# A change to a kernel

A Trainium2 kernel in raw Bass for eight cores. Each change is traced through the code before it is run; then its result is given, and at the end why.

## The inputs

From the reference program:

~~~python
D_MODEL = 1024
BATCH = 8
SEQ = 4096
DEPTH = 1
Q_BLOCK = 128
SB_HEAD_DIM = 64
SB_HEADS = D_MODEL // 128
SB_WIDTH = SB_HEADS * SB_HEAD_DIM
SSM_WIDTH = D_MODEL // 2
SSM_GROUP = 16
SSM_GROUPS = SSM_WIDTH // SSM_GROUP
SSM_STATE = 64
N_MEM = 256
XA_HEADS = 4
XA_HEAD_DIM = D_MODEL // XA_HEADS
D_FF = 11 * D_MODEL // 4
CONV_WIDTH = 3
RMS_EPS = 1e-6
IN_WIDTH = 3 * SB_WIDTH + SSM_WIDTH + 2 * D_MODEL
def setup_inputs(seed: int = 0) -> dict:
    key = jax.random.key(seed)
    ks = jax.random.split(key, 32)
    L, D, G, P, C = DEPTH, D_MODEL, SSM_GROUPS, SSM_STATE, SSM_GROUP
    gain = lambda k: 1.0 + _normal(k, (L, D), 0.05)
    return {
        "x": _normal(ks[0], (BATCH, SEQ, D), 1.0),
        "mem": _normal(ks[1], (BATCH, N_MEM, D), 1.0),
        "norm_mix_pre": gain(ks[2]),
        "norm_mix_post": gain(ks[3]),
        "w_in": _normal(ks[4], (L, D, IN_WIDTH), D ** -0.5),
        "b_gate": _normal(ks[5], (L, 2 * D), 0.01),
        "ssm_a_re": -0.5 + _normal(ks[6], (L, G, P), 0.01),
        "ssm_a_im": jnp.pi * jnp.arange(P, dtype=jnp.float32)[None, None, :] + _normal(ks[7], (L, G, P), 0.01),
        "ssm_log_dt": jax.random.uniform(ks[8], (L, G), jnp.float32, math.log(1e-3), math.log(1e-1)),
        "ssm_b_re": _normal(ks[9], (L, G, P, C), (2 * C) ** -0.5),
        "ssm_b_im": _normal(ks[10], (L, G, P, C), (2 * C) ** -0.5),
        "ssm_c_re": _normal(ks[11], (L, G, C, P), (2 * P) ** -0.5),
        "ssm_c_im": _normal(ks[12], (L, G, C, P), (2 * P) ** -0.5),
        "ssm_d": _normal(ks[13], (L, SSM_WIDTH), 1.0),
        "ssm_w_glu": _normal(ks[14], (L, SSM_WIDTH, SSM_WIDTH), SSM_WIDTH ** -0.5),
        "ssm_b_glu": _normal(ks[15], (L, SSM_WIDTH), 0.01),
        "w_branch_attn": _normal(ks[16], (L, SB_WIDTH, D), SB_WIDTH ** -0.5),
        "w_branch_ssm": _normal(ks[17], (L, SSM_WIDTH, D), SSM_WIDTH ** -0.5),
        "w_out": _normal(ks[18], (L, D, D), D ** -0.5),
        "norm_xa_pre": gain(ks[19]),
        "norm_xa_post": gain(ks[20]),
        "norm_mem": gain(ks[21]),
        "xa_wq": _normal(ks[22], (L, D, D), D ** -0.5),
        "xa_wk": _normal(ks[23], (L, D, D), D ** -0.5),
        "xa_wv": _normal(ks[24], (L, D, D), D ** -0.5),
        "xa_wo": _normal(ks[25], (L, D, D), D ** -0.5),
        "norm_ffn_pre": gain(ks[26]),
        "norm_ffn_post": gain(ks[27]),
        "ffn_w_up": _normal(ks[28], (L, D, 2 * D_FF), D ** -0.5),
        "ffn_conv_w": _normal(ks[29], (L, CONV_WIDTH, 2 * D_FF), CONV_WIDTH ** -0.5),
        "ffn_conv_b": _normal(ks[30], (L, 2 * D_FF), 0.01),
        "ffn_w_down": _normal(ks[31], (L, D_FF, D), D_FF ** -0.5),
    }
~~~

## The kernel

This version passes the check below. Parts that the changes do not touch are left out, as marked.

~~~python
import contextlib
import numpy as np
import concourse.bass as bass
import concourse.mybir as mybir
from concourse.bass_utils import run_bass_kernel_spmd
F32 = mybir.dt.float32
BF16 = mybir.dt.bfloat16
I32 = mybir.dt.int32
AF = mybir.ActivationFunctionType
ALU = mybir.AluOpType
AX = mybir.AxisListType
S = 4096
D = 1024
TT = 512
NT = S // TT
DFF = 2816
NMEM = 256
EPS = 1e-6
TWO_PI = 6.283185307179586
NP = 16
SC = 1.0 / 16.0
KB = 1024
class Marks:
    def __init__(self, nc, stack, known):
        self.nc = nc
        self.stack = stack
        self.known = known
        self.sems = {}
        self.count = {}
        self.value = {}
        self.passed = {}
    def sem(self, name):
        if name not in self.sems:
            self.sems[name] = self.stack.enter_context(self.nc.semaphore(name))
            self.count[name] = 0
        return self.sems[name]
    def up(self, *key):
        s = self.sem(key[0])
        self.count[key[0]] += 1
        assert key not in self.value, key
        self.value[key] = self.count[key[0]]
        return s, 1
    def dma(self, *key):
        s = self.sem(key[0])
        self.count[key[0]] += 16
        self.value[key] = self.count[key[0]]
        return s, 16
    def need(self, engine, *keys):
        out = []
        for key in keys:
            if key is None:
                continue
            v = self.known[key] if self.known is not None else 1
            if self.passed.get((engine, key[0]), 0) < v:
                self.passed[(engine, key[0])] = v
                out.append((self.sem(key[0]), v))
        return out
def halves(ap2d):
    n = ap2d.shape[1] // 2
    return [ap2d[:, 0:n], ap2d[:, n:2 * n]]
def attention_steps():
    out = []
    for t in range(NT):
        nkb = 4 * t + 4
        out += [(t, p, kb, nkb - 1 - kb) for p in range(4) for kb in range(nkb - 1, -1, -1)]
    return out
STEPS = attention_steps()
def first_col(t, kb):
    return max(0, 128 * (kb - 4 * t))
class Plan:
    def __init__(self):
        self.order = []
        self.bank = {}
        self.prior = {}
        self.slot = {}
        self.spent = {}
        self.holder = {}
    def banks(self, units, ring):
        n = 0
        for u in units:
            if u[0] == "fill" and (u[1] != "dn" or u[5] == 0):
                key = u[1:5] if u[1] == "dn" else u[1:]
                b = ring[n % len(ring)]
                n += 1
                self.bank[key] = b
                self.prior[key] = self.holder.get(b)
                self.holder[b] = key
# ... lines 88 to 105 left out
    def __init__(self):
        self.at = 0.0
        self.units = []
    def put(self, when, *unit):
        self.units.append((when, len(self.units), unit))
    def fill(self, us, *key, after=0.0):
        self.at = max(self.at, after)
        self.put(self.at, "fill", *key)
        self.at += us
        return self.at
    def sorted(self):
        return [(w, u) for w, _, u in sorted(self.units, key=lambda z: (z[0], z[1]))]
def post_units(L, tag, t, tb, end):
    L.put(end + 2.2, "pl", tag, t, tb)
    L.put(end + 3.2, "pr", tag, t, tb)
    L.put(end + 4.6, "pn", tag, t, tb)
    L.put(end + 6.4, "px", tag, t, tb)
    return end + 7.4
def dense_line(t):
    L = Line()
# ... lines 126 to 173 left out
        L.put(e + 0.1, "th", "x", t, tb)
    ready = e + 1.6
    for n in range(44):
        f, v = n // 2, n % 2
        e = L.fill(8 * mm, "up", t, f, v, after=ready)
        L.put(e + 0.1, "c1", t, n)
        L.put(e + 0.3, "c2", t, n)
        L.put(e + 1.95, "c3", t, n)
        if f % 4 == 3 or f == 21:
            L.put(e + 2.2, "ch", t, v, f // 4)
            if v:
                L.put(e + 1.0, "ge4", t, f // 4)
                for i in range(4 * (f // 4), f + 1):
                    L.put(e + 2.6 + 0.5 * (i % 4), "am", t, i)
# ... lines 188 to 201 left out
def branch_line():
    L = Line()
    step = 13.0
    for i in range(16):
        t, hf = i // 2, i % 2
        b = 8.0 + step * i
        if hf == 0 and t:
            L.put(b - 19.0, "uld", t)
        L.put(b - 4.0, "fill", "V", t, hf, 0)
        L.put(b - 3.9, "fill", "V", t, hf, 1)
        for part in range(3):
            L.put(b + 1.4 * part, "rot", t, hf, part)
            L.put(b + 7.0 + 1.5 * part, "unr", t, hf, part)
        L.put(b + 4.4, "scan", t, hf, 0)
        L.put(b + 5.8, "scan", t, hf, 1)
        for y in range(2):
            L.put(b + 12.2 + 4.2 * y, "fill", "y", t, hf, y)
            L.put(b + 18.0 + 0.1 * y, "gelu", t, hf, y)
        if hf:
            L.put(b + 18.4, "yst", t)
            for co in range(4):
                g = b + 18.15 + (step * (1 + co // 2) + 0.15 * co if t < NT - 1 else 9.0 + 3.6 * co)
                L.put(g, "fill", "glu", t, co)
                L.put(g + 0.05, "gt", t, co)
                L.put(g + 3.4 + (1.4 * (co % 2) if t < NT - 1 else -1.4), "gy", t, co)
            L.put(g + 6.0, "osst", t)
    units = L.sorted()
    cut = 1 + [u for w, u in units].index(("fill", "y", 7, 1, 1))
    begin = units[cut - 1][0]
    tail = [(w - begin, u) for w, u in units[cut:]]
    L.units = [(w, n, u) for n, (w, u) in enumerate(units[:cut])]
    return L, tail
MEM_CHUNKS = [(k, n) for k in ("mk", "mq", "mv") for n in range(8)] + [("mo", h, half) for half in range(2) for h in range(4)]
def chunk_of(key):
    return MEM_CHUNKS.index((key[0], key[1]) if key[0] != "mo" else ("mo", key[1], key[3]))
def last_fill(c):
    k = MEM_CHUNKS[c]
    return k if k[0] != "mo" else ("mo", k[1], 1, k[2])
def memory_units():
    out = [[("fill", "mt", kc), ("mte", kc)] for kc in range(8)]
    fills = [("mk", n) for n in range(8)] + [("mq", n) for n in range(8)] + [("mf", kc, hp) for kc in range(8) for hp in range(2)]
    fills += [("mv", n) for n in range(8)] + [("mo", h, mb, half) for half in range(2) for h in range(4) for mb in range(2)]
    for key in fills:
        units = [("fill",) + key, (key[0] + "e",) + key[1:]]
        if key[0] != "mf" and last_fill(chunk_of(key)) == key:
            c = chunk_of(key)
            units += [("mwc", c + 2)] if c + 2 < 32 else []
            units += [("mwl", c + 6)] if c + 6 < 32 else []
        out.append(units)
    return out
def attention_units(n):
    first, second, third = [], [], []
# ... lines 254 to 269 left out
def merge(line, steps, more=()):
    for w, u in more:
        line.put(w, *u)
    units = line.sorted()
    end = units[-1][0]
    begin = units[0][0]
    att = [a for n in steps for a in attention_units(n)]
    out, k = [], 0
    for w, u in units:
        while k < len(att) and (k + 0.5) * (end - begin) / len(att) <= w - begin:
            out += att[k]
            k += 1
        out.append(u)
    for a in att[k:]:
        out += a
    return out
SPLIT = [62]
# ... lines 287 to 289 left out
MEM_FROM = 100
def make_plan():
    P = Plan()
    first = [("x", 0, 0), ("x", 0, 1), ("wld", 0), ("consts",), ("x", 0, 2), ("x", 0, 3), ("wld", 1), ("n1", 0, 0), ("n1x", 0, 0), ("n1", 0, 1), ("n1x", 0, 1), ("nat",)]
# ... lines 294 to 301 left out
    casts = list(range(N_PIECES))
# ... lines 303 to 307 left out
    for F in range(16 * NT):
# ... lines 309 to 341 left out
                trs.append(("th0", g // 4, g % 4))
        elif trs:
            first.append(trs.pop())
        while setup and spent_on < (F - 9) * SETUP_US / (MEM_FROM - 13):
            spent_on += setup_us(SETUP[setup[0]])
            first.append(("set", setup.pop(0)))
        if F % 12 == 8:
            first.append(("cast", casts.pop(0), ("pe_f", "ip", t, n)))
        if F > MEM_FROM + 1:
            while mem and (n_mem - len(mem)) * (16 * NT - 2 - MEM_FROM) <= n_mem * (F - MEM_FROM - 1):
                first += mem.pop(0)
    first += [("ie", NT - 1, 15), ("st", NT - 1, 3)]
    for m in mem:
        first += m
    P.banks(first[done:], [0, 1, 2, 3, 4, 5, 6, 7])
    line, tail = branch_line()
    second = [("uld", 0), ("meet", "in")] + merge(line, range(0, SPLIT[0]))
    third = []
    for t in range(NT):
        third.append(("begin", t))
        third += merge(dense_line(t), range(SPLIT[t], SPLIT[t + 1]) if t < 7 else [], tail if t == 0 else [])
    paced = []
    for u in second:
        paced.append(u)
        if u[0] == "rot" and u[3] == 2 and (2 * u[1] + u[2]) % 3:
            if 2 * u[1] + u[2] < 14:
                paced.append(("cast", casts.pop(0), ("dve_ssm", "rot") + u[1:3]))
        if u == ("fill", "V", 6, 1, 1):
            paced.append(("prefetch",))
    rest = paced + [("ssm",)]
    for u in third:
        rest.append(u)
    assert not casts, casts
    P.holder = {}
    P.banks(rest, [5, 6, 7])
    rest = first[done:] + rest
    first = first[:done]
    last_use, groups = {}, []
    for i, u in enumerate(rest):
        if u[0] == "fill":
            g = group_of(u[1:])
# ... lines 383 to 388 left out
    begin = {s: rest.index(("prefetch",)) for s in range(3)}
    begin[3] = max(rest.index(("osst", 5)), begin[0])
    begin[4] = max(rest.index(("gy", 6, 3)), begin[0])
    for n, g in enumerate(groups):
        s = n % 5
        before = held[s]
        i = last_use[before] if before else begin[s]
        P.slot[g] = s
        P.spent[g] = rest[i][1:] if before else None
# ... lines 398 to 422 left out
    P.order = first + out
    return P
SETUP = (["zero", "adt", "tc", "lam1", "ang", "tC", "tS"] + ["pow%d" % n for n in range(2, 9)] + ["mu2", "mu3", "rho", "f1", "f2", "Cn", "Bb"]
         + ["Eb%d" % n for n in range(4)] + ["FF0", "FF1", "Tb0", "FF2", "Tb1", "FF3", "Tb2", "FF4", "Tb3", "FF5"] + ["Ea%d" % n for n in range(4)]
         + ["FF6", "Ta0", "FF7", "Ta1", "FF8", "Ta2", "EE0", "Ta3", "EE1", "EE2", "EE3", "G0", "G1", "g0", "G2", "g1", "G3", "g2", "g3", "end", "Cm", "H0", "H1", "H2", "H3"])
def setup_us(name):
    if name in ("FF0", "EE0", "Eb3"):
        return 1.6
    if name[:2] in ("FF", "EE", "Ea", "Eb", "Bb"):
        return 4.2
    return {"tC": 3.4, "tS": 3.4, "ang": 1.3, "rho": 2.2, "Cn": 1.8, "f2": 2.0, "tc": 1.6, "lam1": 1.6, "zero": 2.0, "end": 0.4}.get(name, 2.8 if name[0] == "g" else 1.2)
SETUP_US = sum(setup_us(name) for name in SETUP)
N_SETUP = len(SETUP)
N_PIECES = 1 + 6 + 1 + 8 + 3
def program(nc, st, known):
    M = Marks(nc, st, known)
    up, dma, need = M.up, M.dma, M.need
    P = make_plan()
    order, bank_of, prior, slot_of, spent = P.order, P.bank, P.prior, P.slot, P.spent
    def din(name, shape):
        return nc.dram_tensor(name, list(shape), F32, kind="ExternalInput").ap()
# ... lines 444 to 457 left out
    out_d = nc.dram_tensor("out", [S, D], F32, kind="ExternalOutput").ap()
    def scratch(name, shape):
        return nc.dram_tensor(name, list(shape), BF16, kind="Internal").ap()
# ... lines 461 to 472 left out
    def sb(name, shape, dt):
        return st.enter_context(nc.sbuf_tensor(name, list(shape), dt))
# ... lines 475 to 485 left out
    convw = cols2[:, 0:132].rearrange("p (t c) -> p t c", t=3)
    convb = cols2[:, 132:176]
# ... lines 488 to 509 left out
    ATT = 52 * KB
    REST = 150 * KB
    att_mem = sb("att_mem", [128, ATT // 2], BF16)
    work = sb("work", [128, REST // 2], BF16)
    pp = [st.enter_context(nc.psum_tensor("pp%d" % i, [128, 1024], F32)) for i in range(4)]
    ps = [pp[i // 2][:, 512 * (i % 2):512 * (i % 2) + 512] for i in range(8)]
    def carve(t, off, shape, dt):
        esz = 2 if dt == BF16 else 4
        n = int(np.prod(shape[1:]))
        ap = t[0:shape[0], off // 2:(off + n * esz) // 2]
        if esz == 4:
            ap = ap.bitcast(dt)
        if len(shape) == 3:
            ap = ap.rearrange("p (a b) -> p a b", a=shape[1])
        if len(shape) == 4:
            ap = ap.rearrange("p (a b c) -> p a b c", a=shape[1], b=shape[2])
        return ap
    class Region:
        def __init__(self, t, off, end):
            self.t, self.off, self.end = t, off, end
        def __call__(self, shape, dt):
            esz = 2 if dt == BF16 else 4
            ap = carve(self.t, self.off, shape, dt)
            self.off += (int(np.prod(shape[1:])) * esz + 31) // 32 * 32
            assert self.off <= self.end, (self.off, self.end)
            return ap
# ... lines 536 to 552 left out
    BaR, BaI, BbR, BbI, CaR, CaI, CbRt, CbIt, G0, R0, G1 = [rt([128, NP, 128], BF16) for _ in range(11)]
# ... lines 554 to 557 left out
    FFR = rs1([128, NP, 288], F32); FFI = rs1([128, NP, 288], F32)
    EER = rs1([128, NP, 128], F32); EEIn = rs1([128, NP, 128], F32)
# ... lines 560 to 576 left out
    s_dt, s_th, s_mag, s_u, s_v, s_w, s_c, s_s = [rq([128, NP], F32) for _ in range(8)]
    s_ti = sb("s_ti", [128, NP], I32)[:]
    fR = rq([128, NP], F32); fI = rq([128, NP], F32)
    lamR = rq([128, 9, NP], F32); lamI = rq([128, 9, NP], F32)
    muR = sb("muR", [128, 4, NP], F32)[:]; muI = rq([128, 4, NP], F32)
    r2 = Region(work, 40 * KB, 76 * KB)
    Ub = [r2([128, NP, 128], BF16) for _ in range(2)]
    osb = [r2([128, 4, TT], BF16), carve(work, 24 * KB, [128, 4, TT], BF16)]
    ygT = [r2([128, 4, TT], BF16), carve(work, 32 * KB, [128, 4, TT], BF16)]
    yg = r2([128, NP, 128], BF16)
    A1 = r2([128, 8, 64], F32); A2 = r2([128, 8, 64], F32)
    VtR = r2([128, 8, 64], F32); VtI = r2([128, 8, 64], F32)
    XtR = r2([128, 8, 64], F32); XtI = r2([128, 8, 64], F32)
# ... lines 590 to 610 left out
    cg = [rb([128, 4, TT], F32) for _ in range(2)]
    cv = rb([128, 8, TT], F32)
# ... lines 613 to 623 left out
    PT = [rgx([128, 8, 128], BF16) for _ in range(2)]
# ... lines 625 to 639 left out
    for g_ in range(3):
        r0, r1_ = 1024 * g_, min(1024 * (g_ + 1), DFF)
        pieces.append(("down_%d" % g_, halves(down_d[r0:r1_, :]), halves(wbf["down"][r0:r1_, :])))
    def rows_of(key, k0, k1, c0, c1):
        return wbf[key].rearrange("(kc p) n -> p kc n", p=128)[:, k0:k1, c0:c1]
    def weights_of(g):
        k, *a = g
        if k == "ga":
            return [(rows_of("w_in", 0, 8, 2048 + 512 * a[1], 2560 + 512 * a[1]), "w_in_%d" % (4 + a[1]), 0, 8, 512)]
        if k == "gs":
            return [(rows_of("w_in", 0, 8, 3072 + 512 * a[1], 3584 + 512 * a[1]), "w_in_%d" % (6 + a[1]), 0, 8, 512)]
        if k == "br":
            return [(rows_of(s_, 0, 4, 512 * a[1], 512 * a[1] + 512), s_, 2048 * i, 4, 512) for i, s_ in enumerate(("w_ba", "w_bs"))]
        if k == "wout":
            return [(rows_of("w_out", 0, 8, 512 * a[1], 512 * a[1] + 512), "w_out", 0, 8, 512)]
        if k in ("xq", "xo"):
            return [(rows_of(k, 0, 8, 512 * a[1], 512 * a[1] + 512), None, 0, 8, 512)]
        if k == "up":
            j = a[1]
            return [(rows_of("up", 0, 8, DFF * v + 256 * j, DFF * v + 256 * j + 256), "up_%s%d" % ("gv"[v], j // 3), 2048 * v, 8, 256) for v in range(2)]
        if k == "dn":
            h, kg = a[1:]
            k0, k1 = 8 * kg, min(8 * kg + 8, 22)
            return [(rows_of("down", k0, k1, 512 * h, 512 * h + 512), "down_%d" % kg, 0, k1 - k0, 512)]
        raise ValueError(g)
    def chunk_source(c):
        k, *a = MEM_CHUNKS[c]
        rows = {"mk": wk_d, "mv": wv_d, "mq": wq_d, "mo": wo_d}[k].rearrange("(kc p) n -> p kc n", p=128)
        if k == "mo":
            return rows[:, 2 * a[0]:2 * a[0] + 2, 512 * a[1]:512 * a[1] + 512], 2
        return rows[:, :, 128 * a[0]:128 * a[0] + 128], 8
    def chunk_view(c):
        k = 2 if MEM_CHUNKS[c][0] == "mo" else 8
        return mwb[c % 4].rearrange("p (k n) -> p k n", k=k)
    def wview(g, part=0):
        flat = ring[slot_of[g]].rearrange("p a b -> p (a b)")
        _, _, off, k, n = weights_of(g)[part]
        return flat[:, off:off + k * n].rearrange("p (k n) -> p k n", k=k)
    def landed(g):
        return ("slot%d" % slot_of[g], g, len(weights_of(g)) - 1)
    def freed(key):
        if key is None:
            return []
        k, *a = key
        if k == "tr0":
            return [("dve_th", "0") + tuple(a)]
        if k == "ip":
            return [("act_ip",) + tuple(a)]
        if k == "V":
            return [("dve_ssm", "rot", a[0], a[1])]
        if k == "y":
# ... lines 691 to 713 left out
        raise ValueError(key)
    def bank(*key):
        return ps[bank_of[key]]
    def meeting(engine, eng, name):
        eng.drain().then_inc(*up(engine + "_meet", name))
        return [(e + "_meet", name) for e in ("pe", "act", "dve") if e != engine]
    def pe_program(pe):
        def transposes(o, src, ident):
            for i in range(8):
                mm = pe.transpose(out=o[:, i * 128:(i + 1) * 128], in_=src(i), identity=ident)
            return mm
        def fill(k, a):
# ... lines 726 to 753 left out
                        mm = pe.matmul(o, lhsT=h_[:, kc, i * 128:(i + 1) * 128], rhs=ring[c][:, kc, :], start=(kc == 0), stop=(kc == 7))
                    else:
                        mm = pe.matmul(o, lhsT=ring[c][:, kc, i * 128:(i + 1) * 128], rhs=h_[:, kc, :], start=(kc == 0), stop=(kc == 7))
                mm.then_inc(*done)
            elif k == "V":
                t, hf, im = a
                for w in need("pe", ("u%d" % (t % 2), t, 3)):
                    pe.wait_ge(*w)
                Ta, Tb = (BaI, BbI) if im else (BaR, BbR)
                for j in range(8):
                    q = 8 * hf + j
                    uv = Ub[t % 2][:, q, :].rearrange("p (c h) -> p h c", h=2)
                    pe.matmul(o[:, 64 * j:64 * j + 64], lhsT=Ta[:, q, :], rhs=uv[:, 0, :], start=True, stop=False)
                    mm = pe.matmul(o[:, 64 * j:64 * j + 64], lhsT=Tb[:, q, :], rhs=uv[:, 1, :], start=False, stop=True)
                mm.then_inc(*done)
            elif k == "y":
                t, hf, y = a
                for w in need("pe", ("dve_ssm", "xs", t, hf)):
                    pe.wait_ge(*w)
                for j in range(4):
                    q = 8 * hf + 4 * y + j
                    oq = o[:, 128 * j:128 * j + 128]
                    ov = oq.rearrange("p (c h) -> p h c", h=2)
                    uv = Ub[t % 2][:, q, :].rearrange("p (c h) -> p h c", h=2)
                    xr, xi = XsR[:, 4 * y + j, :], XsI[:, 4 * y + j, :]
                    pe.matmul(oq, lhsT=G0[:, q, :], rhs=Ub[t % 2][:, q, :], start=True, stop=False, skip_group_check=True)
                    pe.matmul(oq, lhsT=R0[:, q, :], rhs=Ub[t % 2][:, q, :], start=False, stop=False, skip_group_check=True)
                    pe.matmul(ov[:, 1, :], lhsT=G1[:, q, :], rhs=uv[:, 0, :], start=False, stop=False, skip_group_check=True)
                    pe.matmul(ov[:, 0, :], lhsT=CaR[:, q, :], rhs=xr, start=False, stop=False, skip_group_check=True)
                    pe.matmul(ov[:, 0, :], lhsT=CaI[:, q, :], rhs=xi, start=False, stop=True, skip_group_check=True)
                    pe.matmul(ov[:, 1, :], lhsT=CbRt[:, q, :], rhs=xr, start=False, stop=False, skip_group_check=True)
                    mm = pe.matmul(ov[:, 1, :], lhsT=CbIt[:, q, :], rhs=xi, start=False, stop=True, skip_group_check=True)
                mm.then_inc(*done)
# ... lines 787 to 999 left out
    def setup_bank_free(name):
        i = setup_fills.index(name)
        if i < 3:
            return [("act_set", "Cb"), ("dve_set", "Br")]
        before = setup_fills[i - 2]
        return [("dve_set", "g" + before[1])] if before[0] == "G" else [("act_set", before)]
    def act_program(act):
        junk_marks = []
        def next_junk(*mark):
            if len(junk_marks) >= 2:
                for w in need("act", junk_marks[-2]):
                    act.wait_ge(*w)
            junk_marks.append(mark)
            return junk[len(junk_marks) % 2]
        def rsqrt_cols(key, o, tmp, src, scale, eps):
            act.activation(out=tmp, in_=src, func=AF.Ln, scale=scale, bias=eps).then_inc(*up("act_ln", *key))
            for w in need("act", ("act_ln",) + key):
                act.wait_ge(*w)
            act.activation(out=o, in_=tmp, func=AF.Exp, scale=-0.5).then_inc(*up("act_rs", *key))
# ... lines 1019 to 1069 left out
        for i, (dst, src) in enumerate(const_rows[:8]):
            act.dma_start(out=dst, in_=src).then_inc(*dma("ld_natA", "all" if i == 7 else i))
        for u in order:
# ... lines 1073 to 1165 left out
            elif k == "mqe":
                n = a[0]
                for w in need("act", ("pe_f", "mq", n), ("pe_f", "mt", 7)):
                    act.wait_ge(*w)
                act.activation(out=wqT[n], in_=bank("mq", n).bitcast(BF16), func=AF.Copy).then_inc(*up("act_mem", "mq", n))
            elif k in ("mfe", "moe"):
                for w in need("act", ("pe_f", k[:2]) + a, ("mst%d" % (mst_no[u] % 4), stores[mst_no[u] - 4]) if mst_no[u] >= 4 else None):
                    act.wait_ge(*w)
                act.activation(out=mst[mst_no[u] % 4], in_=bank(k[:2], *a), func=AF.Copy).then_inc(*up("act_mem", k[:2], *a))
            elif k == "gx":
                t, m, i = a
                key = ("ga", "gs")[i]
                g = 8 * t + m - 2
                for w in need("act", ("pe_f", key, t, m), ("dve_gate", "bs", g // 8, g % 8) if g >= 0 else None, ("dve_c", "nbgate")):
                    act.wait_ge(*w)
                act.activation(out=e2[m % 2][:, i, :], in_=bank(key, t, m), func=AF.Exp, scale=-1.0, bias=nbgate[:, 8 * i + m:8 * i + m + 1]).then_inc(*up("act_gate", "gx", t, m, i))
            elif k == "gl":
                t, m = a
                for w in need("act", ("act_gate", "gx", t, m, 1)):
                    act.wait_ge(*w)
                act.activation(out=e2[m % 2], in_=e2[m % 2], func=AF.Ln, bias=1.0).then_inc(*up("act_gate", "gl", t, m))
            elif k == "ge":
                t, m = a
                for w in need("act", ("act_gate", "gl", t, m)):
                    act.wait_ge(*w)
                act.activation(out=e2[m % 2], in_=e2[m % 2], func=AF.Exp, scale=-1.0).then_inc(*up("act_gate", "ge", t, m))
            elif k == "pl":
                tag, t, tb = a
# ... lines 1194 to 1197 left out
            elif k == "pn":
                tag, t, tb = a
                c1 = slice(tb, tb + 1)
                for w in need("act", ("dve_pr", tag, t, tb)):
                    act.wait_ge(*w)
                act.activation(out=next_junk("act_sqN", tag, t, tb), in_=xres[:, tb, :], func=AF.Square, accum_out=ssN[:, c1]).then_inc(*up("act_sqN", tag, t, tb))
                for w in need("act", ("act_sqN", tag, t, tb)):
                    act.wait_ge(*w)
# ... lines 1206 to 1209 left out
                    act.wait_ge(*w)
                for hh in range(2):
                    c = 4 * tb + 2 * hp + hh
                    x = act.activation(out=Pm[tb % 2][:, 2 * hp + hh, :], in_=bank("xs", t, tb, hp)[:, 256 * hh:256 * hh + 256], func=AF.Exp, scale=SC,
                                       bias=nmx[:, c:c + 1], accum_out=sm[:, c:c + 1])
                x.then_inc(*up("act_xx", t, tb, hp))
            elif k == "ge4":
                t, b = a
                nf = min(4, 22 - 4 * b)
                for w in need("act", ("dve_ffn", "ch", t, 0, b)):
                    act.wait_ge(*w)
                act.activation(out=cg[b % 2][:, 0:nf, :], in_=cg[b % 2][:, 0:nf, :], func=AF.Gelu_apprx_tanh).then_inc(*up("act_gelu", t, b))
    def dve_program(dve):
        serial = {"n": 0}
        def after_last():
            if serial["n"]:
                for w in need("dve", ("dve_set", serial["n"])):
                    dve.wait_ge(*w)
        def done(*names):
            serial["n"] += 1
            s = up("dve_set", serial["n"])
            for nm in names:
                M.value[("dve_set", nm)] = M.value[("dve_set", serial["n"])]
            return s
        def tt(o, a, b, op, *names):
            after_last()
            dve.tensor_tensor(out=o, in0=a, in1=b, op=op).then_inc(*done(*names))
        def turns(ang, tint, tnf, shift, u_, name):
            after_last()
            dve.tensor_scalar(out=u_, in0=ang, scalar1=1.0 / TWO_PI, scalar2=shift, op0=ALU.mult, op1=ALU.add).then_inc(*done())
            after_last()
            dve.tensor_copy(out=tint, in_=u_).then_inc(*done())
            after_last()
            dve.tensor_copy(out=tnf, in_=tint).then_inc(*done())
            tt(u_, u_, tnf, ALU.subtract, *([name] if name else []))
        def cmul(oR, oI, aR, aI, bR, bI):
            tt(s_u, aR, bR, ALU.mult)
            tt(s_v, aI, bI, ALU.mult)
            tt(s_w, aR, bI, ALU.mult)
            tt(s_c, aI, bR, ALU.mult)
            tt(oR, s_u, s_v, ALU.subtract)
            tt(oI, s_w, s_c, ALU.add)
        def bc(z):
            return z.unsqueeze(2).to_broadcast([128, NP, 32])
        def cmul_b(oR, oI, sR, sI, xR, xI, neg_im=False, name=None):
            after_last()
            dve.tensor_tensor(out=p1, in0=xR, in1=sR, op=ALU.mult)
# ... lines 1257 to 1267 left out
        def copy(o, i, *names):
            after_last()
            dve.tensor_copy(out=o, in_=i).then_inc(*done(*names))
# ... lines 1271 to 1389 left out
        def to_columns(dst, src, gi):
            return dve.tensor_tensor(out=dst, in0=src.bitcast(BF16)[:, 0:1024].rearrange("p (k t) -> p k t", k=8),
                                     in1=gcols[:, gi, :].unsqueeze(2).to_broadcast([128, 8, 128]), op=ALU.mult)
        def own(*key):
            for w in need("dve", key):
                dve.wait_ge(*w)
# ... lines 1396 to 1409 left out
        for u in order:
# ... lines 1411 to 1423 left out
                dve.tensor_scalar(out=xn1[g % 2], in0=xin[g % 4], scalar1=rstdN[:, tb:tb + 1], scalar2=None, op0=ALU.mult).then_inc(*up("dve_xn", "0", t, tb))
# ... lines 1425 to 1443 left out
            elif k == "r":
# ... lines 1445 to 1452 left out
                if kbi:
                    for w in need("dve", ("dve_R", n - 1)):
                        dve.wait_ge(*w)
                    if c1 > c0:
                        dve.tensor_copy(out=rn[:, :, c0:c1], in_=s_[:, :, c0:c1])
                    dve.tensor_tensor(out=rn[:, :, c1:TT], in0=ro[:, :, c1:TT], in1=s_[:, :, c1:TT], op=ALU.add).then_inc(*up("dve_R", n))
                else:
                    dve.tensor_copy(out=rn[:, :, c0:TT], in_=s_[:, :, c0:TT]).then_inc(*up("dve_R", n))
            elif k == "oa":
                t, p = a
                i = 4 * t + p
                for w in need("dve", ("pe_av", last_step[t, p]), ("oast%d" % (i % 2), (i - 2) // 4, (i - 2) % 4) if i >= 2 else None):
                    dve.wait_ge(*w)
                dve.tensor_copy(out=oast[i % 2], in_=ps[4]).then_inc(*up("dve_oa", t, p))
            elif k == "rot":
                t, hf, part = a
# ... lines 1469 to 1472 left out
                if part == 0:
                    for w in need("dve", ("pe_f", "V", t, hf, 1)):
                        dve.wait_ge(*w)
                    if i >= 0:
                        own("dve_ssm", "xs", i // 2, i % 2)
                    dve.tensor_tensor(out=f2(A1), in0=vre, in1=Cq, op=ALU.mult)
                    dve.tensor_tensor(out=f2(A2), in0=vim, in1=Sq, op=ALU.mult).then_inc(*up("dve_ssm", "a", t, hf))
                elif part == 1:
                    dve.tensor_tensor(out=f2(XtR), in0=vim, in1=Cq, op=ALU.mult)
                    dve.tensor_tensor(out=f2(XtI), in0=vre, in1=Sq, op=ALU.mult).then_inc(*up("dve_ssm", "rot", t, hf))
                else:
                    own("dve_ssm", "a", t, hf)
                    dve.tensor_tensor(out=f2(VtR), in0=f2(A1), in1=f2(A2), op=ALU.add).then_inc(*up("dve_ssm", "vr", t, hf))
                    own("dve_ssm", "rot", t, hf)
                    dve.tensor_tensor(out=f2(VtI), in0=f2(XtR), in1=f2(XtI), op=ALU.subtract).then_inc(*up("dve_ssm", "vi", t, hf))
            elif k == "scan":
                t, hf, part = a
                qs = slice(8 * hf, 8 * hf + 8)
                rz = f2(rhoz[:, qs, :])
                if part == 0:
                    if t:
                        own("dve_ssm", "xs", t - 1, hf)
                        dve.tensor_tensor(out=XcR[:, qs], in0=rho8[:, qs], in1=XdR[t % 2][:, qs], op=ALU.mult)
                        dve.tensor_tensor(out=XcI[:, qs], in0=rho8[:, qs], in1=XdI[t % 2][:, qs], op=ALU.mult).then_inc(*up("dve_ssm", "c1", t, hf))
                        own("dve_ssm", "c1", t, hf)
                        dve.tensor_tensor(out=VtR[:, :, 0:1], in0=VtR[:, :, 0:1], in1=XcR[:, qs].unsqueeze(2), op=ALU.add)
                        dve.tensor_tensor(out=VtI[:, :, 0:1], in0=VtI[:, :, 0:1], in1=XcI[:, qs].unsqueeze(2), op=ALU.add).then_inc(*up("dve_ssm", "c2", t, hf))
                        own("dve_ssm", "c2", t, hf)
                    else:
                        own("dve_ssm", "vi", t, hf)
                    dve.tensor_tensor_scan(out=f2(XtR), data0=rz, data1=f2(VtR), initial=0.0, op0=ALU.mult, op1=ALU.add).then_inc(*up("dve_ssm", "sr", t, hf))
                else:
                    dve.tensor_tensor_scan(out=f2(XtI), data0=rz, data1=f2(VtI), initial=0.0, op0=ALU.mult, op1=ALU.add).then_inc(*up("dve_ssm", "si", t, hf))
            elif k == "unr":
                t, hf, part = a
# ... lines 1508 to 1510 left out
                if part == 0:
                    own("dve_ssm", "sr", t, hf)
                    dve.tensor_tensor(out=f2(A1), in0=f2(XtR), in1=Cq, op=ALU.mult)
                    own("dve_ssm", "si", t, hf)
                    dve.tensor_tensor(out=f2(A2), in0=f2(XtI), in1=Sq, op=ALU.mult).then_inc(*up("dve_ssm", "u1", t, hf))
                elif part == 1:
                    own("dve_ssm", "u1", t, hf)
                    dve.tensor_tensor(out=f2(XtI), in0=f2(XtI), in1=Cq, op=ALU.mult)
                    dve.tensor_tensor(out=f2(XtR), in0=f2(XtR), in1=Sq, op=ALU.mult).then_inc(*up("dve_ssm", "u2", t, hf))
                else:
                    n = (t + 1) % 2
# ... lines 1522 to 1528 left out
                    dve.tensor_tensor(out=XdI[n][:, qs].unsqueeze(2), in0=XtI[:, :, 63:64], in1=XtR[:, :, 63:64], op=ALU.add)
                    dve.tensor_tensor(out=XsI[:, :, 1:64], in0=XtI[:, :, 0:63], in1=XtR[:, :, 0:63], op=ALU.add).then_inc(*up("dve_ssm", "xs", t, hf))
            elif k == "gy":
                t, co = a
# ... lines 1533 to 1575 left out
            elif k == "px":
                tag, t, tb = a
                for w in need("dve", ("act_rs", "n" + tag, t, tb), ("pe_f", "tr", tag, t, tb - 2) if tb >= 2 else None):
                    dve.wait_ge(*w)
                dve.tensor_scalar(out=xn[tb % 2], in0=xres[:, tb, :], scalar1=rstdN[:, tb:tb + 1], scalar2=None, op0=ALU.mult).then_inc(*up("dve_xn", tag, t, tb))
            elif k == "th":
                tag, t, tb = a
                for w in need("dve", ("pe_f", "tr", tag, t, tb)):
                    dve.wait_ge(*w)
                to_columns(hT[:, :, tb * 128:(tb + 1) * 128], bank("tr", tag, t, tb), 1 if tag == "o" else 2).then_inc(*up("dve_th", tag, t, tb))
            elif k == "xm":
                t, tb, hp = a
                c = slice(4 * tb + 2 * hp, 4 * tb + 2 * hp + 2)
                for w in need("dve", ("pe_f", "xs", t, tb, hp)):
                    dve.wait_ge(*w)
                dve.tensor_reduce(out=mx[:, c], in_=bank("xs", t, tb, hp).rearrange("p (h m) -> p h m", h=2), axis=AX.X, op=ALU.max).then_inc(*up("dve_xa", "mx", t, tb, hp))
                own("dve_xa", "mx", t, tb, hp)
                dve.tensor_scalar(out=nmx[:, c], in0=mx[:, c], scalar1=-SC, scalar2=None, op0=ALU.mult).then_inc(*up("dve_xa", "xm", t, tb, hp))
# ... lines 1594 to 1601 left out
            elif k == "xe":
                t, tb = a
                for w in need("dve", ("pe_f", "xt", t, tb), ("pe_f", "xo", t, tb - 2, 1) if tb >= 2 else None):
                    dve.wait_ge(*w)
                dve.tensor_copy(out=PT[tb % 2], in_=bank("xt", t, tb).bitcast(BF16).rearrange("p (a b) -> p a b", a=8)).then_inc(*up("dve_xa", "xe", t, tb))
            elif k == "ch":
                t, v, b = a
                nf = min(4, 22 - 4 * b)
                co = cv[:, 4 * (b % 2):4 * (b % 2) + nf, 0:2] if v else cg[b % 2][:, 0:nf, 0:2]
                own("dve_ffn", "c3", t, 2 * (4 * b + nf - 1) + v)
                dve.tensor_tensor(out=co, in0=co, in1=hc[:, 22 * v + 4 * b:22 * v + 4 * b + nf, :], op=ALU.add).then_inc(*up("dve_ffn", "ch", t, v, b))
            elif k in ("c1", "c2", "c3"):
                t, n = a
                f, v = n // 2, n % 2
                chunk = f + 22 * v
                co = cg[(f // 4) % 2][:, f % 4, :] if v == 0 else cv[:, f % 8, :]
                src = bank("up", t, f, v)
                if k == "c1":
                    for w in need("dve", ("pe_f", "up", t, f, v), ("pool_am", t, f - 8) if f >= 8 else None):
                        dve.wait_ge(*w)
                    dve.tensor_scalar(out=co, in0=src, scalar1=convw[:, 2, chunk:chunk + 1], scalar2=convb[:, chunk:chunk + 1], op0=ALU.mult, op1=ALU.add).then_inc(*up("dve_ffn", "c1", t, n))
                elif k == "c2":
                    for w in need("dve", ("dve_ffn", "c1", t, n)):
                        dve.wait_ge(*w)
                    dve.scalar_tensor_tensor(out=co[:, 1:TT], in0=src[:, 0:TT - 1], scalar=convw[:, 1, chunk:chunk + 1], in1=co[:, 1:TT], op0=ALU.mult, op1=ALU.add).then_inc(*up("dve_ffn", "c2", t, n))
                elif k == "c3":
                    own("dve_ffn", "c2", t, n)
                    for w in need("dve", ("pool_hc", t)):
                        dve.wait_ge(*w)
                    dve.tensor_copy(out=halo[:, chunk, :], in_=src[:, TT - 2:TT])
                    dve.scalar_tensor_tensor(out=co[:, 2:TT], in0=src[:, 0:TT - 2], scalar=convw[:, 0, chunk:chunk + 1], in1=co[:, 2:TT], op0=ALU.mult, op1=ALU.add).then_inc(*up("dve_ffn", "c3", t, n))
    def pool_program(pool):
        pool.memset(ident_f[:], 1.0).then_inc(*up("pool_c", "i0"))
# ... lines 1635 to 1640 left out
        for i, (dst, src) in enumerate(const_rows[8:]):
# ... lines 1642 to 1659 left out
        pool.memset(XdI[0][:], 0.0).then_inc(*up("pool_c", "Xc"))
        def cast(i):
            name, src, dst = pieces[i]
            for w in need("pool", ("cast_" + pieces[i - 2][0],) if i >= 2 else None):
                pool.wait_ge(*w)
            for s_, d_ in zip(src, dst):
                pool.dma_start(out=d_, in_=s_).then_inc(*dma("cast_" + name))
# ... lines 1667 to 1686 left out
                pool.tensor_tensor(out=actT[:, f, :], in0=cg[(f // 4) % 2][:, f % 4, :], in1=cv[:, f % 8, :], op=ALU.mult).then_inc(*up("pool_am", t, f))
    def sp_program(sp):
        for u in order:
# ... lines 1690 to 1753 left out
                n = 4 * t + 4
                sp.dma_start(out=qp[j], in_=q_s[t, p]).then_inc(*dma("kv%d" % j, t, p, 2))
                sp.dma_start(out=Kp[j][:, 0:128 * n], in_=k_s[p][:, 0:128 * n]).then_inc(*dma("kv%d" % j, t, p, 0))
                sp.dma_start(out=Vp[j][:, 0:n, :], in_=v_s[p][:, 0:n, :]).then_inc(*dma("kv%d" % j, t, p, 1))
            elif k == "uld":
                t = a[0]
                for w in need("sp", ("pe_f", "y", t - 2, 1, 1) if t >= 2 else ("dve_xn", "0", NT - 1, 3), ("st1", t, 3)):
                    sp.wait_ge(*w)
                src = u_s[t].rearrange("(q c) (j k) -> j c q k", c=32, j=4)
                for j in range(4):
                    sp.dma_start(out=Ub[t % 2][32 * j:32 * j + 32, :, :], in_=src[j]).then_inc(*dma("u%d" % (t % 2), t, j))
            elif k == "yst":
                t = a[0]
                for w in need("sp", ("act_ssm", "gelu", t, 1, 1)):
                    sp.wait_ge(*w)
                if t >= 2:
                    for w in need("sp", ("dve_ssm", "gy", t - 2, 3)):
# ... lines 1771 to 1775 left out
            elif k == "osst":
                t = a[0]
                for w in need("sp", ("dve_ssm", "gy", t, 3)):
                    sp.wait_ge(*w)
                sp.dma_start(out=os_s[t], in_=osb[t % 2 if t < NT - 1 else 0].rearrange("p a b -> p (a b)")).then_inc(*dma("osst", t))
            elif k in ("mfe", "moe"):
                for w in need("sp", ("act_mem", k[:2]) + a):
# ... lines 1783 to 1789 left out
                sp.dma_start(out=dst, in_=mst[mst_no[u] % 4]).then_inc(*dma("mst%d" % (mst_no[u] % 4), u))
            elif k == "ldw":
                if spent[a] is not None:
                    for w in need("sp", ("pe_f",) + spent[a]):
                        sp.wait_ge(*w)
                else:
                    for w in need("sp", ("pe_f", "ip", NT - 1, 15), ("dve_ssm", "gy", NT - 2, 3) if slot_of[a] == 4 else ("osst", 5) if slot_of[a] == 3 else None):
                        sp.wait_ge(*w)
                for i, (src, cast, off, kn, n) in enumerate(weights_of(a)):
                    if cast:
                        for w in need("sp", ("cast_" + cast,)):
                            sp.wait_ge(*w)
                    else:
                        for w in need("sp", *[("mst%d" % i, stores[i - 4]) for i in range(4)]):
                            sp.wait_ge(*w)
                    sp.dma_start(out=wview(a, i), in_=src).then_inc(*dma("slot%d" % slot_of[a], a, i))
            elif k == "gains":
                for w in need("sp", ("pe_f", "y", NT - 1, 1, 1)):
# ... lines 1808 to 1853 left out
def build():
    counts = None
    for _ in range(2):
        nc = bass.Bass("TRN2", target_bir_lowering=False)
        with contextlib.ExitStack() as st:
            counts = program(nc, st, counts)
    return nc
_CACHE = {}
_PARAM_SHAPES = {
# ... lines 1863 to 1869 left out
def make_in_maps(inputs, ncores=8):
    params = {k: np.ascontiguousarray(np.asarray(inputs[k], dtype=np.float32).reshape(shp)) for k, shp in _PARAM_SHAPES.items()}
    x = np.asarray(inputs["x"], dtype=np.float32)
    mem = np.asarray(inputs["mem"], dtype=np.float32)
    maps = []
    for b in range(ncores):
        m = dict(params)
        m["x"] = np.ascontiguousarray(x[b])
        m["mem"] = np.ascontiguousarray(mem[b])
        maps.append(m)
    return maps
def kernel(**inputs):
    if "nc" not in _CACHE:
        _CACHE["nc"] = build()
    nc = _CACHE["nc"]
    in_maps = make_in_maps(inputs, 8)
    res = run_bass_kernel_spmd(nc, in_maps, core_ids=list(range(8)))
    out = np.stack([np.asarray(res.results[b]["out"], dtype=np.float32) for b in range(8)], axis=0)
    return out
~~~

## The check

Each version is built for the chip and then run in the instruction-level simulator with its race detector on. The run must end, and the outputs must be finite and agree with the reference within bounds. A version can fail by a data race, a semaphore race, a deadlock, NaN or inf, wrong values, a read of memory that it has not written, or a refusal by the build. The simulator fills memory that was never written with NaN and refuses most reads of bytes that still belong to an earlier tile.

## Change 1, to the kernel above

~~~diff
--- before.py
+++ after.py
@@ -177,8 +177,8 @@
         f, v = n // 2, n % 2
         e = L.fill(8 * mm, "up", t, f, v, after=ready)
         L.put(e + 0.1, "c1", t, n)
-        L.put(e + 0.3, "c2", t, n)
-        L.put(e + 1.95, "c3", t, n)
+        L.put(e + (0.3 if t < NT - 1 else 1.9), "c2", t, n)
+        L.put(e + (1.95 if t < NT - 1 else 2.0), "c3", t, n)
         if f % 4 == 3 or f == 21:
             L.put(e + 2.2, "ch", t, v, f // 4)
             if v:
@@ -205,8 +205,8 @@
     for i in range(16):
         t, hf = i // 2, i % 2
         b = 8.0 + step * i
-        if hf == 0 and t:
-            L.put(b - 19.0, "uld", t)
+        if hf == 0 and t > 1:
+            L.put(b - 32.0, "uld", t)
         L.put(b - 4.0, "fill", "V", t, hf, 0)
         L.put(b - 3.9, "fill", "V", t, hf, 1)
         for part in range(3):
@@ -345,7 +345,9 @@
         while setup and spent_on < (F - 9) * SETUP_US / (MEM_FROM - 13):
             spent_on += setup_us(SETUP[setup[0]])
             first.append(("set", setup.pop(0)))
-        if F % 12 == 8:
+        if F in (114, 118):
+            first.append(("uld", (F - 114) // 4))
+        if F % 12 == 8 and F < MEM_FROM - 8:
             first.append(("cast", casts.pop(0), ("pe_f", "ip", t, n)))
         if F > MEM_FROM + 1:
             while mem and (n_mem - len(mem)) * (16 * NT - 2 - MEM_FROM) <= n_mem * (F - MEM_FROM - 1):
@@ -355,7 +357,7 @@
         first += m
     P.banks(first[done:], [0, 1, 2, 3, 4, 5, 6, 7])
     line, tail = branch_line()
-    second = [("uld", 0), ("meet", "in")] + merge(line, range(0, SPLIT[0]))
+    second = [("meet", "in")] + merge(line, range(0, SPLIT[0]))
     third = []
     for t in range(NT):
         third.append(("begin", t))
@@ -368,12 +370,18 @@
                 paced.append(("cast", casts.pop(0), ("dve_ssm", "rot") + u[1:3]))
         if u == ("fill", "V", 6, 1, 1):
             paced.append(("prefetch",))
+    spots = {("fill", "ga", 0, 1), ("fill", "ga", 0, 5), ("fill", "up", 0, 0, 0)}
     rest = paced + [("ssm",)]
     for u in third:
         rest.append(u)
+        if u in spots:
+            rest.append(("cast", casts.pop(0), ("pe_f",) + u[1:]))
     assert not casts, casts
     P.holder = {}
-    P.banks(rest, [5, 6, 7])
+    cut = rest.index(("begin", NT - 1))
+    P.banks(rest[:cut], [5, 6, 7])
+    P.holder.update({b: ("att",) for b in range(5)})
+    P.banks(rest[cut:], [0, 1, 2, 3, 4, 5, 6, 7])
     rest = first[done:] + rest
     first = first[:done]
     last_use, groups = {}, []
@@ -580,7 +588,8 @@
     lamR = rq([128, 9, NP], F32); lamI = rq([128, 9, NP], F32)
     muR = sb("muR", [128, 4, NP], F32)[:]; muI = rq([128, 4, NP], F32)
     r2 = Region(work, 40 * KB, 76 * KB)
-    Ub = [r2([128, NP, 128], BF16) for _ in range(2)]
+    Ub = [r2([128, NP, 128], BF16) for _ in range(2)] + [carve(work, 4 * KB * i, [128, NP, 128], BF16) for i in range(4)]
+    Ub += Ub[0:2]
     osb = [r2([128, 4, TT], BF16), carve(work, 24 * KB, [128, 4, TT], BF16)]
     ygT = [r2([128, 4, TT], BF16), carve(work, 32 * KB, [128, 4, TT], BF16)]
     yg = r2([128, NP, 128], BF16)
@@ -681,6 +690,8 @@
         if key is None:
             return []
         k, *a = key
+        if k == "att":
+            return [("dve_oa", NT - 1, 3)]
         if k == "tr0":
             return [("dve_th", "0") + tuple(a)]
         if k == "ip":
@@ -757,12 +768,12 @@
                 mm.then_inc(*done)
             elif k == "V":
                 t, hf, im = a
-                for w in need("pe", ("u%d" % (t % 2), t, 3)):
+                for w in need("pe", ("u%d" % t, t, 3)):
                     pe.wait_ge(*w)
                 Ta, Tb = (BaI, BbI) if im else (BaR, BbR)
                 for j in range(8):
                     q = 8 * hf + j
-                    uv = Ub[t % 2][:, q, :].rearrange("p (c h) -> p h c", h=2)
+                    uv = Ub[t][:, q, :].rearrange("p (c h) -> p h c", h=2)
                     pe.matmul(o[:, 64 * j:64 * j + 64], lhsT=Ta[:, q, :], rhs=uv[:, 0, :], start=True, stop=False)
                     mm = pe.matmul(o[:, 64 * j:64 * j + 64], lhsT=Tb[:, q, :], rhs=uv[:, 1, :], start=False, stop=True)
                 mm.then_inc(*done)
@@ -774,10 +785,10 @@
                     q = 8 * hf + 4 * y + j
                     oq = o[:, 128 * j:128 * j + 128]
                     ov = oq.rearrange("p (c h) -> p h c", h=2)
-                    uv = Ub[t % 2][:, q, :].rearrange("p (c h) -> p h c", h=2)
+                    uv = Ub[t][:, q, :].rearrange("p (c h) -> p h c", h=2)
                     xr, xi = XsR[:, 4 * y + j, :], XsI[:, 4 * y + j, :]
-                    pe.matmul(oq, lhsT=G0[:, q, :], rhs=Ub[t % 2][:, q, :], start=True, stop=False, skip_group_check=True)
-                    pe.matmul(oq, lhsT=R0[:, q, :], rhs=Ub[t % 2][:, q, :], start=False, stop=False, skip_group_check=True)
+                    pe.matmul(oq, lhsT=G0[:, q, :], rhs=Ub[t][:, q, :], start=True, stop=False, skip_group_check=True)
+                    pe.matmul(oq, lhsT=R0[:, q, :], rhs=Ub[t][:, q, :], start=False, stop=False, skip_group_check=True)
                     pe.matmul(ov[:, 1, :], lhsT=G1[:, q, :], rhs=uv[:, 0, :], start=False, stop=False, skip_group_check=True)
                     pe.matmul(ov[:, 0, :], lhsT=CaR[:, q, :], rhs=xr, start=False, stop=False, skip_group_check=True)
                     pe.matmul(ov[:, 0, :], lhsT=CaI[:, q, :], rhs=xi, start=False, stop=True, skip_group_check=True)
@@ -1213,6 +1224,14 @@
                     x = act.activation(out=Pm[tb % 2][:, 2 * hp + hh, :], in_=bank("xs", t, tb, hp)[:, 256 * hh:256 * hh + 256], func=AF.Exp, scale=SC,
                                        bias=nmx[:, c:c + 1], accum_out=sm[:, c:c + 1])
                 x.then_inc(*up("act_xx", t, tb, hp))
+            elif k == "c1" and a[0] == NT - 1:
+                t, n = a
+                f, v = n // 2, n % 2
+                chunk = f + 22 * v
+                co = cg[(f // 4) % 2][:, f % 4, :] if v == 0 else cv[:, f % 8, :]
+                for w in need("act", ("pe_f", "up", t, f, v), ("pool_am", t, f - 8) if f >= 8 else None):
+                    act.wait_ge(*w)
+                act.activation(out=co, in_=bank("up", t, f, v), func=AF.Identity, scale=convw[:, 2, chunk:chunk + 1], bias=convb[:, chunk:chunk + 1]).then_inc(*up("act_c1", n))
             elif k == "ge4":
                 t, b = a
                 nf = min(4, 22 - 4 * b)
@@ -1478,6 +1497,8 @@
                     dve.tensor_tensor(out=f2(A1), in0=vre, in1=Cq, op=ALU.mult)
                     dve.tensor_tensor(out=f2(A2), in0=vim, in1=Sq, op=ALU.mult).then_inc(*up("dve_ssm", "a", t, hf))
                 elif part == 1:
+                    for w in need("dve", *([("st0", NT - 1, 2), ("st1", NT - 1, 3)] if i < 0 else [])):
+                        dve.wait_ge(*w)
                     dve.tensor_tensor(out=f2(XtR), in0=vim, in1=Cq, op=ALU.mult)
                     dve.tensor_tensor(out=f2(XtI), in0=vre, in1=Sq, op=ALU.mult).then_inc(*up("dve_ssm", "rot", t, hf))
                 else:
@@ -1616,12 +1637,14 @@
                 chunk = f + 22 * v
                 co = cg[(f // 4) % 2][:, f % 4, :] if v == 0 else cv[:, f % 8, :]
                 src = bank("up", t, f, v)
-                if k == "c1":
+                if k == "c1" and t == NT - 1:
+                    continue
+                elif k == "c1":
                     for w in need("dve", ("pe_f", "up", t, f, v), ("pool_am", t, f - 8) if f >= 8 else None):
                         dve.wait_ge(*w)
                     dve.tensor_scalar(out=co, in0=src, scalar1=convw[:, 2, chunk:chunk + 1], scalar2=convb[:, chunk:chunk + 1], op0=ALU.mult, op1=ALU.add).then_inc(*up("dve_ffn", "c1", t, n))
                 elif k == "c2":
-                    for w in need("dve", ("dve_ffn", "c1", t, n)):
+                    for w in need("dve", ("dve_ffn", "c1", t, n) if t < NT - 1 else ("act_c1", n)):
                         dve.wait_ge(*w)
                     dve.scalar_tensor_tensor(out=co[:, 1:TT], in0=src[:, 0:TT - 1], scalar=convw[:, 1, chunk:chunk + 1], in1=co[:, 1:TT], op0=ALU.mult, op1=ALU.add).then_inc(*up("dve_ffn", "c2", t, n))
                 elif k == "c3":
@@ -1757,11 +1780,11 @@
                 sp.dma_start(out=Vp[j][:, 0:n, :], in_=v_s[p][:, 0:n, :]).then_inc(*dma("kv%d" % j, t, p, 1))
             elif k == "uld":
                 t = a[0]
-                for w in need("sp", ("pe_f", "y", t - 2, 1, 1) if t >= 2 else ("dve_xn", "0", NT - 1, 3), ("st1", t, 3)):
+                for w in need("sp", ("dve_xn", "0", NT - 1, 3) if t < 2 else ("pe_f", "ip", NT - 1, 15) if t < 6 else ("pe_f", "y", t - 6, 1, 1), ("st1", t, 3)):
                     sp.wait_ge(*w)
                 src = u_s[t].rearrange("(q c) (j k) -> j c q k", c=32, j=4)
                 for j in range(4):
-                    sp.dma_start(out=Ub[t % 2][32 * j:32 * j + 32, :, :], in_=src[j]).then_inc(*dma("u%d" % (t % 2), t, j))
+                    sp.dma_start(out=Ub[t][32 * j:32 * j + 32, :, :], in_=src[j]).then_inc(*dma("u%d" % t, t, j))
             elif k == "yst":
                 t = a[0]
                 for w in need("sp", ("act_ssm", "gelu", t, 1, 1)):
@@ -1793,7 +1816,7 @@
                     for w in need("sp", ("pe_f",) + spent[a]):
                         sp.wait_ge(*w)
                 else:
-                    for w in need("sp", ("pe_f", "ip", NT - 1, 15), ("dve_ssm", "gy", NT - 2, 3) if slot_of[a] == 4 else ("osst", 5) if slot_of[a] == 3 else None):
+                    for w in need("sp", ("pe_f", "ip", NT - 1, 15), ("dve_ssm", "gy", NT - 2, 3) if slot_of[a] == 4 else ("osst", 5) if slot_of[a] == 3 else ("pe_f", "y", 2 * slot_of[a] + 3, 1, 1) if slot_of[a] < 2 else None):
                         sp.wait_ge(*w)
                 for i, (src, cast, off, kn, n) in enumerate(weights_of(a)):
                     if cast:
~~~

### Trace

1. The hunks, in order.
 - `dense_line`: tile 7's `c2` and `c3` move to e+1.9 and e+2.0.
 - `branch_line`: `uld` only for t > 1, at b-32.
 - `make_plan`: `uld` 0 and 1 at F = 114 and 118; casts only for F < 92; the leading `("uld", 0)` of `second` goes; three casts follow dense fills of tile 0; tile 7's banks rotate over 0 to 7, with prior `("att",)` on banks 0 to 4.
 - Buffers: `Ub` gains four carves at work 0, 4, 8 and 12 KB; entries 6 and 7 alias 0 and 1.
 - `freed` gets `att`; PE `V` and `y` use `Ub[t]`, and `V` waits on semaphore `u<t>`.
 - ACT gets `c1` of tile 7; DVE skips it, and `c2` waits on `act_c1`.
 - DVE `rot` part 1 waits on `st0` and `st1`.
 - SP: new waits for `uld` and for `ldw` of slots 0 and 1.

2. Cast count. `N_PIECES = 1 + 6 + 1 + 8 + 3` is 19. The first phase now gives F = 8, 20, 32, 44, 56, 68, 80, which is 7. The paced rule takes i in 1, 2, 4, 5, 7, 8, 10, 11, 13, which is 9. `spots` adds 3. The sum is 19, so `assert not casts` holds if the three spots occur once each. `paced` is built before the loop over `third`, so the last three pops are pieces 16 to 18, which are the `down_` pieces.

3. Can an `ldw` of `down` stand on SP before its cast can run? The casts wait for `("pe_f", "ga", 0, 1)`, `("ga", 0, 5)` and `("up", 0, 0, 0)`. The `dn` groups follow eleven `up` groups in tile 0. With `s = n % 5`, a `dn` group's slot is released by a group five earlier, which is an `up` group after j = 0. The placement lines 398 to 422 are left out. By the printed slot rule the third cast's trigger lies earlier than any `dn` load, and SP's wait on `cast_down_*` is still made, so data order is kept.

4. `Ub` geometry. One entry is 16*128*2 = 4096 bytes. `Ub[0]` and `Ub[1]` are 40-48 KB; `Ub[2]` to `Ub[5]` are 0-16 KB. A ring slot is read as [.., 8, 512] BF16, 8 KB, and the osb and ygT carves at 24 and 32 KB match slots 3 and 4, whose loads wait on `osst` 5 and `gy` 6. So slot 0 covers `Ub[2]` and `Ub[3]`, and slot 1 covers `Ub[4]` and `Ub[5]`. The ring definition itself is left out.

5. Writes into that space. `uld` 2 to 5 wait for `("pe_f", "ip", NT - 1, 15)`, the last reader of the first phase's ring. `uld` 6 waits `("pe_f", "y", 0, 1, 1)`, `uld` 7 waits y(1,1,1): these are the last PE reads of `Ub[0]` and `Ub[1]`. Line times: uld 2 at 60-32 = 28; uld 6 at 164-32 = 132, with y(0,1,1) at 21+16.4 = 37.4; uld 7 at 158. SP therefore never waits for a later unit.

6. Reuse by weights. For slot 0 the wait is y(2*0+3,1,1) = y(3,1,1), the last read of `Ub[3]`; PE issues y(2) earlier, and matmuls complete in program order according to the Trainium skill's TensorE page. Slot 1 waits y(5,1,1), the last read of `Ub[5]`. `prefetch` follows V(6,1,1) at 173.1 while y(5,1,1) stands at 151+16.4 = 167.4, so no cycle arises. Slot 2 holds no `Ub` entry.

7. Semaphores. Each `u<t>` now gets four DMAs of 16, once, and PE waits for key (t, 3), value 64. The total can be met only when all four have landed, which is what the Trainium skill's DMA page requires when DMAs share a semaphore. Six names more plus `act_c1` are seven.

8. The early `uld` 0 and 1. F = 114 is tile 7, n = 2. The wait is `("dve_xn", "0", 7, 3)`. Tile 7's `ip` fills need all four transposed blocks, so that DVE unit precedes F = 112 in the order and SP cannot block its own input. `st1` (0,3) and (1,3) are long issued. Is 40-48 KB still in use then? The same key released it before, and `dve_xn` 7,3 is the last reader of xin. The layout lines are left out.

9. What did the late `uld` 0 order implicitly? V(0) waited for a DMA issued on SP after the last stores. That link is gone. `r2` puts A1 and A2 at 60-64, VtR and VtI at 64-68, XtR and XtI at 68-72 KB. Part 1 of the first `rot` now waits `("st0", 7, 2)` and `("st1", 7, 3)` before writing XtR. Part 0 writes A1 and A2 without that wait, which raises the question whether a stage lies at 60-64. Two 4 KB stages before 76 fit 68-76; part 1's placement agrees with this, but the declaring lines are left out. PE, ACT and DVE reads of the first phase are closed by `("meet", "in")`.

10. `c1` on ACT. Identity takes the PSUM bank as fp32 input with [128,1] scale and bias, which ACT accepts. For f >= 8 it waits `pool_am` f-8, the last reader of that cg or cv slot. For f < 8, as to tile 6's users of that slot, `pe_f up 7` comes after PE's `dn` fills of tile 6, which need every `am` of tile 6. `convw` and `convb` are written in setup, whose lines are left out; DVE used them through six tiles, and ACT has since waited on those tiles' `ch`.

11. `c2` waits `("act_c1", n)`, `c3` waits `c2`, so ACT and DVE do not read the bank together. ACT increments `act_c1` in n order. With mm near 0.216, fills are about 1.73 apart; `c3` at 2.0 precedes `ch` at 2.2, and `ge4` at e+1.0 follows the v = 0 `ch` at about e+0.47. ACT's `ge4` waits for a `ch` that needs only earlier `act_c1` counts. Nothing printed still waits on `("dve_ffn", "c1", 7, n)`. The `continue` skips only the rest of the chain.

12. Banks. `cut` is `("begin", 7)`; tile 7 merges with `[]`, so no attention unit follows. Its first five fills get banks 0 to 4 and wait `dve_oa` (7,3). That copy waits `pe_av` of the last step, which needs the last probabilities, hence the last ACT reads of the score banks; earlier DVE reads precede it in DVE's strict FIFO. Bank 4 itself is what `oa` reads. Banks 5 to 7 keep their real holders. `dve_oa` depends on SP's `oast` store only, not on a tile 7 fill.

13. Weighing. No printed line gives a race, a cycle or a missing writer. The riskiest new access is the store into work 0-16 KB by `uld` 2 to 5 against the weight prefetch; `("pe_f", "y", 2 * slot_of[a] + 3, 1, 1)` closes it. What remains open is an unseen user of 40-64 KB late in the first phase, which would show as a data race. The forecast is a pass.

Verdict before the run: it passes the check (chance of passing: 80 in 100).

### Result

The version passed the check. It also gave the right result on a Trainium2 chip.

## Why change 1 passed

A near version failed with a data race:

~~~text
RaceCondition: Single-core race (core 0)
WRITE(work) without proper synchronization with prior op READ(work) that updates st1 to 256, but this WRITE only waited on st1 >= 240. The prior op is SDMA packets on HWDGE queue of SP (qSPDynamicHW) engines 0,1,2,3,4,5,6,7,8,9,10,11,12,13,14,15 (#160 on engine 0).
Prior Instruction I-36994 :  SP DMACopy out=[dt.bfloat16@u_s_set+1835008:[[512, 128], [65536, 4], [1, 512]]] in=[dt.bfloat16@work_set+36864:[[76800, 128], [512, 4], [1, 512]]] queue=qSPDynamicHW mode=Copy oob_is_err=True cce_op=AluOpType.bypass single_packet=False ant_dge_precooked=True  update:S[st1]+=16
[cut]
~~~

From that version to this one:

~~~diff
--- before.py
+++ after.py
@@ -1498,4 +1498,6 @@
                     dve.tensor_tensor(out=f2(A2), in0=vim, in1=Sq, op=ALU.mult).then_inc(*up("dve_ssm", "a", t, hf))
                 elif part == 1:
+                    for w in need("dve", *([("st0", NT - 1, 2), ("st1", NT - 1, 3)] if i < 0 else [])):
+                        dve.wait_ge(*w)
                     dve.tensor_tensor(out=f2(XtR), in0=vim, in1=Cq, op=ALU.mult)
                     dve.tensor_tensor(out=f2(XtI), in0=vre, in1=Sq, op=ALU.mult).then_inc(*up("dve_ssm", "rot", t, hf))
~~~

The change could most easily have broken where `("uld", 0)` leaves the head of `second`. There its load came on SP's queue after the last stage stores, and `V` of tile 0 waits for it, so `rot` came after those loads. The DMA page says that within one queue of one SDMA engine a later descriptor's completion guarantees that an earlier one has finished reading. Issued at F = 114, `uld` 0 goes ahead of the last stores and gives no such order.

The near version differs only by lacking the wait in `rot` part 1. Its message shows the exposed store: `work_set+36864` in 2-byte elements is byte 73728, so the store reads 72 to 76 KB of `work`. Its target offset 1835008 is 7 * 262144, tile 7. It raises `st1` to 256, while the later write had waited only for 240.

The racing write is cut from the message. The printed `scan` and `rot` writes end at 72 KB, so it is likely a later write of tile 0's first half, to a buffer declared in left-out lines after the `r2` buffers printed up to 72 KB. The added `("st0", NT - 1, 2), ("st1", NT - 1, 3)` stands on DVE before `XtR` and every later DVE write, and `i < 0` covers the first half. The deciding rule, from the message and the DMA page: an engine's write over a DMA source needs that DMA's full count, here 256, or the completion of a later DMA on the same queue and SDMA engines.

The trace in hindsight. Step 9 decided it: it asked what the late `uld` 0 had ordered, named the lost link and quoted the new waits. Step 13 ranked another access as riskiest.

False: step 3, "an up group after j = 0": of tile 0's six `dn` groups the sixth has the first `dn` group five earlier. Step 10, "through six tiles": tiles 0 to 6 are seven. Step 12, "on SP's `oast` store only": `oa` also waits for `pe_av`.

Steps 8 and 9 guessed the layout; steps 3, 4, 10 and 11 also leaned on left-out lines. The message puts one stage at 72 to 76 KB, as step 9 supposed; the pass settles the doubt about 40 to 64 KB for the detector.

To carry over. When a DMA load is issued earlier on its queue, list the earlier DMAs whose reads its completion used to cover and now does not, and check that each buffer they read has, before an engine next writes it, a wait for the full count or for a later DMA on the same queue and SDMA engines.
